# A change to a kernel

A Trainium2 kernel in raw Bass. Each change is traced through the code before it is run; then its result is given, and at the end why.

## The inputs

From the reference program:

~~~python
D_MODEL = 1024
BATCH = 1
SEQ = 512
DEPTH = 1
GRID_W = 64
CTX_LEN = 256
ATTN_HEADS = 4
ATTN_QK_DIM = 64
ATTN_V_DIM = 2 * ATTN_QK_DIM
ATTN_WIDTH = ATTN_HEADS * ATTN_V_DIM
QKV_WIDTH = 3 * ATTN_WIDTH
AXIS_DIM = ATTN_QK_DIM // 2
ROPE_THETA = 10000.0
Q_BLOCK = 128
POOL_WIDTH = D_MODEL - ATTN_WIDTH
POOL_WINDOWS = (2, 4, 8, 16)
N_POOL_GROUPS = len(POOL_WINDOWS)
POOL_GROUP = POOL_WIDTH // N_POOL_GROUPS
IN_WIDTH = QKV_WIDTH + POOL_WIDTH
N_EXPERTS = 64
TOP_K = 8
N_GROUPS = 8
TOPK_GROUPS = 4
EXPERT_DIM = 256
SHARED_DIM = 256
ROUTED_SCALE = 2.5
EXPERT_BLOCK = 256
EPS = 1e-6
kernel_name = "hybrid_diffattn_pool_moe_dit_layer"
_drawn_inputs = setup_inputs
def setup_inputs(seed: int = 0) -> dict:
    key = jax.random.key(seed)
    ks = jax.random.split(key, 32)
    f32 = jnp.float32
    L, D, E, F, FS = DEPTH, D_MODEL, N_EXPERTS, EXPERT_DIM, SHARED_DIM
    def nrm(k, shape, scale=1.0):
        return jax.random.normal(k, shape, f32) * scale
    def gain(k, shape, s=0.05):
        return 1.0 + s * jax.random.normal(k, shape, f32)
    return {
        "x": nrm(ks[0], (BATCH, SEQ, D)),
        "c": nrm(ks[1], (BATCH, D)),
        "ctx": nrm(ks[2], (BATCH, CTX_LEN, D)),
        "c_ctx": nrm(ks[3], (D,)),
        "w_ada": nrm(ks[4], (L, D, 6 * D), D ** -0.5),
        "b_ada": nrm(ks[5], (L, 6 * D), 0.01),
        "g_pre_mix": gain(ks[6], (L, D)),
        "g_post_mix": gain(ks[7], (L, D)),
        "g_pre_ffn": gain(ks[8], (L, D)),
        "g_post_ffn": gain(ks[9], (L, D)),
        "w_in": nrm(ks[10], (L, D, IN_WIDTH), D ** -0.5),
        "lambda_q1": nrm(ks[11], (L, ATTN_QK_DIM), 0.1),
        "lambda_k1": nrm(ks[12], (L, ATTN_QK_DIM), 0.1),
        "lambda_q2": nrm(ks[13], (L, ATTN_QK_DIM), 0.1),
        "lambda_k2": nrm(ks[14], (L, ATTN_QK_DIM), 0.1),
        "g_subln": gain(ks[15], (L, ATTN_V_DIM)),
        "w_pool": nrm(ks[16], (L, N_POOL_GROUPS, POOL_GROUP, POOL_GROUP), POOL_GROUP ** -0.5),
        "b_pool": nrm(ks[17], (L, POOL_WIDTH), 0.01),
        "pool_scale": gain(ks[18], (L, POOL_WIDTH), 0.1),
        "w_out": nrm(ks[19], (L, D, D), D ** -0.5),
        "w_router": nrm(ks[20], (L, D, E), D ** -0.5),
        "router_bias": nrm(ks[21], (L, E), 0.01),
        "w_e_gate": nrm(ks[22], (L, E, D, F), D ** -0.5),
        "w_e_up": nrm(ks[23], (L, E, D, F), D ** -0.5),
        "w_e_down": nrm(ks[24], (L, E, F, D), F ** -0.5),
        "w_sh_gate": nrm(ks[25], (L, D, FS), D ** -0.5),
        "w_sh_up": nrm(ks[26], (L, D, FS), D ** -0.5),
        "w_sh_down": nrm(ks[27], (L, FS, D), FS ** -0.5),
    }
def setup_inputs(seed=0):
    import zlib
    import numpy as np
    out = dict(_drawn_inputs(seed))
    spreads = {}
    factors = {}
    for name, (base, spread) in spreads.items():
        noise = np.random.default_rng([zlib.crc32(name.encode()), seed]).standard_normal(out[name].shape)
        drawn = base * np.exp(spread * noise) if base else spread * noise
        out[name] = __import__('jax').numpy.asarray(drawn.astype(out[name].dtype))
    for name, factor in factors.items():
        out[name] = (out[name] * factor).astype(out[name].dtype)
    return out
~~~

## The kernel

This version passes the check below. Parts that the changes do not touch are left out, as marked.

~~~python
from contextlib import ExitStack
import concourse.bass as bass
import numpy as np
from concourse import mybir
F32 = mybir.dt.float32
F32R = mybir.dt.float32r
I32 = mybir.dt.int32
U32 = mybir.dt.uint32
ALU = mybir.AluOpType
ACT = mybir.ActivationFunctionType
AX = mybir.AxisListType.X
P = 128
D = 1024
KD = D // P
T = 512
NT = T // P
CTX = 256
NC_ = CTX // P
KEYS = CTX + T
NKEY = KEYS // P
HEADS = 4
E = 64
# ... lines 23 to 45 left out
C_ID = 0
# ... lines 47 to 89 left out
def build(nc, a, hbuf, sums, out):
    with ExitStack() as ctx:
        def sb(name, shape, dt=F32):
            return ctx.enter_context(nc.sbuf_tensor(name, shape, dt))
        def sem(name):
            return ctx.enter_context(nc.semaphore(name))
        xres = sb("xres", [P, NT, D])
        cst = sb("cst", [P, NCONST])
        rows = sb("rows", [P, 4096])
        vec = sb("vec", [P, 192])
# ... lines 100 to 104 left out
        sidx = sb("sidx", [P, 2], I32)
        slot_w = sb("slot_w", [P, PAIRS + 4])
        xg0 = sb("xg0", [P, D])
        brow = sb("brow", [P, E])
        counts = sb("counts", [P, 5, E])
# ... lines 110 to 118 left out
        with ExitStack() as second:
# ... lines 120 to 123 left out
            xg1 = sb2("xg1", [P, D])
        with ExitStack() as third:
            def sb3(name, shape, dt=F32):
                return third.enter_context(nc.sbuf_tensor(name, shape, dt))
            acc = sb3("acc", [P, 2, NT, D])
            fscr = sb3("fscr", [P, D])
        psum = ctx.enter_context(nc.psum_tensor("psum", [P, 4096], F32))
        pp = [psum[:, 1024 * i:1024 * i + 1024] for i in range(4)]
        lamv = lamtab[:, 0:256].rearrange("p (i n) -> p i n", i=4)
        tab = lamtab[0:1, 0:P + 16].bitcast(I32)
        ident = cst[:, C_ID:C_ID + P]
        ones = cst[:, C_ONE:C_ONE + P]
        w_in = ring[:, 8192:24576].rearrange("p (k n) -> p k n", k=KD)
        wa = [r.rearrange("p (k n) -> p k n", k=2)
# ... lines 138 to 143 left out
        xn = rows[:, :].rearrange("p (b k q) -> p b k q", b=4, k=KD)
        hxT = actT[:, 0:4096].rearrange("p (k t) -> p k t", k=KD)
        hcT = actT[:, 4096:6144].rearrange("p (k t) -> p k t", k=KD)
# ... lines 147 to 155 left out
        e12 = [ring[:, c0:c0 + 2 * KEYS].rearrange("p (s n) -> p s n", s=2) for c0 in (20480, 6144, 7680)]
# ... lines 157 to 166 left out
        arow = rows[:, :].rearrange("p (r n) -> p r n", r=4)
# ... lines 168 to 178 left out
        mx = actT[:, 6104:6108].rearrange("p (b s) -> p b s", b=2)
        gsub8 = actT[:, 6038:6039]
        wk = kept[:, 864:896]
        e8 = kept[:, 896:928]
        posm = kept[:, 512:768].rearrange("p (c e) -> p c e", c=NT)
        p8 = kept[:, 768:800]
        sblk = kept[:, 800:832]
        slo = kept[:, 832:864]
        nslo = kept[:, 928:960]
        pick = [r.rearrange("p (k q) -> p k q", k=TOPK) for r in (xres[:, 0, :], rows[:, 0:1024], xres[:, 3, :], xg0[:])]
        place2 = [r.rearrange("p (k v b) -> p k v b", k=TOPK, v=2) for r in (xres[:, 1, :], rows[:, 1024:2048])]
        weq = heads[:, 3072:5120].rearrange("p (c k e) -> p c k e", c=NT, k=TOPK)
        slot_g = cst[:, C_TRI:C_TRI + 4 * (PAIRS + 4)].bitcast(I32)
        vraw = rows[:, 1024:1024 + 2 * PAIRS]
        xg = [xg0[:], xg1[:]]
        xT = xres[:, 0:2, :].rearrange("p b (k q) -> p b k q", k=KD)
        ysb = xres[:, 2:4, :]
        cur_d = rows[:, 0:2048].rearrange("p (j n) -> p j n", j=FJ)
        ysh = [rope[:, 0:1024], xres[:, 2, :], xres[:, 3, :], rows[:, 0:1024]]
        x1b = wring[:, 5 * EW:5 * EW + NT * D].rearrange("p (t n) -> p t n", t=NT)
        sg_sh = rows[:, 2048:2304]
        hmid_sh = rows[:, 2304:2560]
        hT_sh = rows[:, 2560:3072].rearrange("p (b j q) -> p b j q", b=2, j=FJ)
        sg = rows[:, 2048:2304]
        hmid = rows[:, 2304:2560]
# ... lines 204 to 209 stand in the diff
        ssq = vec[:, 88:94]
        rstd = vec[:, 94:100]
        gsub = vec[:, 100:101]
        bpool = vec[:, 101:105]
        pscale = vec[:, 105:109]
        dots = vec[:, 109:111]
        lam = vec[:, 111:112]
        ossq = vec[:, 120:136]
        orst = vec[:, 136:152]
        yssq = vec[:, 152:156]
        yrst = vec[:, 156:160]
        hssq = vec[:, 160:164]
        hrst = vec[:, 164:168]
        fssq = vec[:, 168:172]
        frst = vec[:, 172:176]
        btab = vec[:, 176:180]
        rsum = vec[:, 180:184]
        srow = vec[:, 184:186]
        s_c = sem("c_loaded")
        s_cst = sem("identity_loaded")
# ... lines 230 to 239 stand in the diff
        s_brow = sem("b_ada_loaded")
        s_part = [sem(f"ada_half_row_added{i}") for i in range(2)]
        s_ad2 = sem("ada_shift_scale")
        s_ad0 = sem("ada_bank_cleared")
        s_ad2d = sem("ada_shift_scale_kept")
        s_dots = sem("lambda_dots")
        s_grow = [sem(f"gain_row_loaded{i}") for i in range(3)]
        s_wout = sem("w_out_loaded")
        s_wpool = sem("w_pool_loaded")
        s_wr = sem("router_loaded")
        s_rb = sem("router_bias_loaded")
        s_wg = [sem(f"gate_up_loaded{i}") for i in range(NB)]
        s_wd = [sem(f"down_loaded{i}") for i in range(NB)]
        s_w = sem("gate_up_arrived")
        s_wdn = sem("down_arrived")
        s_hst = [sem(f"h_stored{i}") for i in range(2)]
        s_out = sem("out_stored")
        s_silc = sem("silu_c")
        s_sq = sem("tile_rms")
        s_xn = sem("tile_normalised")
        s_tp = sem("tile_transposed")
        s_tev = sem("tile_evacuated")
        s_adc = sem("ada_columns")
        s_mod = sem("modulated")
        s_ip = sem("in_projection")
        s_ipe = sem("in_projection_evacuated")
# ... lines 266 to 303 left out
        s_tab = sem("block_table")
        s_gi = sem("gather_indices_set")
        s_si = sem("scatter_indices_set")
# ... lines 307 to 313 left out
        s_gt = [sem(f"gathered{i}") for i in range(2)]
# ... lines 315 to 324 left out
        s_yev = sem("down_evacuated")
        s_scat = sem("scattered")
        s_routed = sem("all_scattered")
        s_zero = sem("zeros_ready")
        s_sum0 = sem("sums_cleared")
        s_yin = [[sem(f"sums{j}_loaded{i}") for j in range(2)] for i in range(NT)]
        s_comb = sem("sums_added")
        s_last = sem("last_tile_stored")
        s_mixed = [sem(f"mixed_rows_stored{i}") for i in range(NT)]
        s_frs = sem("final_rms")
        s_fin = sem("final_ready")
        s_pgo = sem("pool_passed")
        s_ca = sem("act_order")
        s_cd = sem("dve_order")
        block = ctx.enter_context(nc.Block())
        NSMALL = 8
        HALF_ROWS = (4, 6, 7, 9, 11, 12, 14, 16)
        UNITS = NT * HEADS
        OUT_POOL = [(j, n) for j in range(HEADS, KD) for n in range(2)]
        def kp(w, n):
            return w.rearrange("(p k) n -> p k n", k=n)
        @block.sync
        def _(sp):
            wada = kp(a["w_ada"][0], KD)
            sp.dma_start(ctx_in, a["ctx"].rearrange("b (c p) d -> p (b c) d", p=P)).then_inc(s_ctx, 16)
# ... lines 350 to 358 stand in the diff
                for i in range(2):
                    if k == 0:
                        sp.wait_ge(s_ad2, 1)
                    else:
                        sp.wait_ge(s_part[i], k)
                    sp.dma_start(wrow[i], wada[:, k, 2 * D + 2048 * i:2 * D + 2048 * i + 2048])\
                      .then_inc(s_wrow[i], 16)
                if k == 0:
                    sp.wait_ge(s_pz, 1)
                    sp.dma_start(part[0:1, :], a["b_ada"][0:1, 2 * D:6 * D]).then_inc(s_brow, 16)
            for i, name in enumerate(("g_post_mix", "g_pre_ffn", "g_post_ffn")):
                sp.wait_ge(s_part[i // 2], KD)
                sp.dma_start(grow[:, i, :], a[name].to_broadcast([P, D])).then_inc(s_grow[i], 16)
            sp.wait_ge(s_ip, 22)
            sp.dma_start(w_out, a["w_out"][0].rearrange("(j p) n -> p j n", p=P)).then_inc(s_wout, 16)
            sp.dma_start(w_r, kp(a["w_router"][0], KD)).then_inc(s_wr, 16)
            sp.dma_start(brow[:], a["router_bias"].to_broadcast([P, E])).then_inc(s_rb, 16)
            def load_gate_up(n):
                srcs = ((a["w_e_gate"][0, n - 1], a["w_e_up"][0, n - 1]) if n else (a["w_sh_gate"][0], a["w_sh_up"][0]))
                for u, src in enumerate(srcs):
                    o = (n % NB) * EW + u * CW
                    sp.dma_start(wring[:, o:o + CW], src.rearrange("(p k) f -> p (k f)", k=KD)).then_inc(s_wg[n % NB], 16)
            def load_down(n):
                src = a["w_e_down"][0, n - 1] if n else a["w_sh_down"][0]
                o = (n % NB) * EW + 2 * CW
                sp.dma_start(wring[:, o:o + CW], src.rearrange("(p j) n -> p (j n)", j=FJ)).then_inc(s_wd[n % NB], 16)
# ... lines 385 to 408 left out
            arrived(0)
            sp.wait_ge(s_oe, UNITS)
            load(1)
            for t in range(NT):
                if t == NT - 1:
                    sp.wait_ge(s_y, NT)
                    load(2)
                sp.wait_ge(s_x1, t + 1)
                sp.dma_start(out[0, t * P:(t + 1) * P, :], xres[:, t, :]).then_inc(s_mixed[t], 16)
                sp.wait_ge(s_h, t + 1)
                sp.dma_start(hbuf[t * P:(t + 1) * P, :], y1[:, t % 2, :]).then_inc(s_hst[t % 2], 16)
            for i in range(2):
                sp.wait_ge(s_hst[i], 16 * NT // 2)
            sp.wait_ge(s_htp, NT)
            load(3)
            sp.wait_ge(s_lg, NT)
            load(4)
            for n in range(1, 3):
                arrived(n)
            sp.wait_ge(s_wkr, 1)
            load(5)
            arrived(3)
            for n in range(NB, NE):
                gate_up_arrived(n - 2)
                if n > NB:
# ... lines 434 to 440 stand in the diff
                    sp.wait_ge(s_gu, last_gate_up_of(n - NB))
                load_gate_up(n)
                if n == NB + 1:
                    sp.wait_ge(s_dn, NT)
                if n > NB + 1:
                    sp.wait_ge(s_dn, last_down_of(n - 1 - NB))
                if n > NB:
                    load_down(n - 1)
            gate_up_arrived(NE - 2)
            down_arrived(NE - 3)
            sp.wait_ge(s_dn, last_down_of(NE - 1 - NB))
            load_down(NE - 1)
            down_arrived(NE - 2)
            arrived(NE - 1)
            sp.wait_ge(s_dn, last_down_of(NE - NB))
            for t in range(ADDED, NT):
                sp.wait_ge(s_mixed[t], 16)
                sp.dma_start(x1b[:, t, :], out[0, t * P:(t + 1) * P, :]).then_inc(s_x1b, 16)
            sp.wait_ge(s_routed, 1)
            for t in range(NT):
                sp.dma_start(acc[:, 0, t, :], sums[t * P:(t + 1) * P, :]).then_inc(s_yin[t][0], 16)
            for t in range(ADDED, NT):
                sp.wait_ge(s_fin, t + 1)
                sp.dma_start(out[0, t * P:(t + 1) * P, :], acc[:, 0, t, :]).then_inc(s_last, 16)
            sp.wait_ge(s_last, 16 * (NT - ADDED))
            sp.wait_ge(s_out, 16 * ADDED)
        @block.gpsimd
        def _(pool):
# ... lines 469 to 477 left out
            pool.wait_ge(s_mod, 2 * KD)
# ... lines 479 to 485 left out
            pool.wait_ge(s_ip, 22)
            pool.memset(zeros, 0.0).then_inc(s_zero, 1)
            hrows = hbuf.rearrange("t (h n) -> (t h) n", h=4)
            def gather(p, q, set_by):
                pool.wait_ge(s_gi, set_by)
                pool.sem_inc(s_pgo, 1)
                for s in range(4):
                    pool.indirect_dma_start(xg[q][:, 256 * s:256 * s + 256], None, hrows,
                                            bass.IndirectOffsetOnAxis(gidx[:, q, s:s + 1].bitcast(U32), 0),
                                            bounds_check=4 * T - 1, oob_is_err=False).then_inc(s_gt[q], 16)
            def scatter(p, q, rows_of_pair, indices_set):
                pool.wait_ge(s_si, indices_set)
                pool.sem_inc(s_pgo, 1)
                pool.indirect_dma_start(sums, bass.IndirectOffsetOnAxis(sidx[:, q:q + 1].bitcast(U32), 0),
                                        rows_of_pair, None, bounds_check=2 * T - 1, oob_is_err=False,
                                        compute_op=ALU.add).then_inc(s_scat, 16)
            def score_of_selected(t):
                pool.wait_ge(s_e8, t + 1)
                pool.tensor_tensor(weq[:, t], weq[:, t], sct[:, t:t + 1, :].to_broadcast([P, TOPK, E]), ALU.mult)\
                    .then_inc(s_wq, 1)
            for t in range(NT):
                score_of_selected(t)
            pool.wait_ge(s_htp, NT)
            for i in range(2):
                pool.wait_ge(s_hst[i], 16 * NT // 2)
            pool.wait_ge(s_tm, NT)
            gather(0, 0, 1)
            pool.wait_ge(s_sh_st[0], 16)
            gather(1, 1, 1)
# ... lines 515 to 525 stand in the diff
                    pool.wait_ge(s_scat, n_landed)
                    scatter(i + (q - 2), q, ysb[:, q], i + (q + 1))
            turns = pool.snap((pairs + 1) // 2)
            n_landed = pool.snap(turns * 32 + 16)
            pool.wait_ge(s_scat, n_landed)
            n_set = pool.snap(turns * 2 + 1)
            scatter(turns * 2 - 2, 0, ysb[:, 0], n_set)
            n_landed = pool.snap(turns * 32 + 32)
            pool.wait_ge(s_scat, n_landed)
            n_set = pool.snap(turns * 2 + 2)
            scatter(turns * 2 - 1, 1, ysb[:, 1], n_set)
            n_landed = pool.snap(turns * 32 + 48)
            pool.wait_ge(s_scat, n_landed)
            pool.sem_inc(s_routed, 1)
            for t in range(ADDED):
                pool.wait_ge(s_mixed[t], 16)
                pool.wait_ge(s_fin, t + 1)
                pool.dma_start(out[0, t * P:(t + 1) * P, :], acc[:, 0, t, :], accum_op=ALU.add).then_inc(s_out, 16)
            n_gathered = pool.snap(turns * 64 + 64)
            for q in range(2):
                pool.wait_ge(s_gt[q], n_gathered)
        @block.scalar
        def _(act):
            order = [0]
            def then(ins):
                order[0] += 1
                ins.then_inc(s_ca, 1)
                act.wait_ge(s_ca, order[0])
# ... lines 554 to 567 stand in the diff
            act.wait_ge(s_cst, 16)
            act.activation(rstd, ssq, ACT.Sqrt, scale=1.0 / D, bias=cst[:, C_EPS:C_EPS + 1]).then_inc(s_sq, 1)
            def keep_turned(t):
                act.wait_ge(s_tp, t + 1)
                dst = hcT[:, :, t * P:(t + 1) * P] if t < NC_ else hxT[:, :, (t - NC_) * P:(t - NC_ + 1) * P]
                act.copy(dst, pp[t % 2][:, :].rearrange("p (k t) -> p k t", k=KD)).then_inc(s_tev, 1)
            for t in range(NC_ + NT):
                keep_turned(t)
            for n in range(22):
                bank = pp[(n % 4) // 2][:, 512 * (n % 2):512 * (n % 2) + 512]
                act.wait_ge(s_ip, n + 1)
                if n < 4:
                    act.copy(kT[:, n, 0:CTX], bank[:, 0:CTX]).then_inc(s_ipe, 1)
                elif n < 12:
                    if n >= 6:
                        act.wait_ge(s_rope, n - 5)
                    act.copy(raw[:, n % 2, :], bank).then_inc(s_ipe, 1)
                elif n < 16:
                    act.copy(pT[:, n - 12, :], bank).then_inc(s_ipe, 1)
                else:
                    act.copy(vv[:, n - 16, :], bank).then_inc(s_ipe, 1)
                if n in HALF_ROWS:
                    k = HALF_ROWS.index(n)
                    act.wait_ge(s_wrow[1], 16 * (k + 1))
                    act.activation(wrow[1], wrow[1], ACT.Copy, scale=sc2[:, k, 0:1]).then_inc(s_pmul, 1)
            act.wait_ge(s_dots, 1)
            then(act.activation(dots, dots, ACT.Exp))
            act.sem_inc(s_sq, 1)
            def exponentials(u, s):
# ... lines 597 to 600 left out
                c0 = 2 * KEYS * (u % 2) + KEYS * s
                act.activation(e12[u % 3][:, s, :], psum[:, c0:c0 + KEYS], ACT.Exp, bias=nmx[:, u % 2, s:s + 1],
                               scale=SCALE, accum_out=lsum[:, u, s:s + 1]).then_inc(s_exp, 1)
            def keep_probabilities(u):
# ... lines 605 to 607 left out
                act.copy(aT[:, u % 2].rearrange("p (b c) q -> p b (c q)", b=2),
# ... lines 609 to 639 left out
            def y_rms(t):
                act.wait_ge(s_y, t + 1)
                then(act.activation(junk, pp[t % 2], ACT.Square, accum_out=yssq[:, t:t + 1]))
                act.activation(yrst[:, t:t + 1], yssq[:, t:t + 1], ACT.Sqrt, scale=1.0 / D,
                               bias=cst[:, C_EPS:C_EPS + 1]).then_inc(s_yrs, 1)
            def h_rms(t):
                act.wait_ge(s_x1, t + 1)
                then(act.activation(junk, xres[:, t, :], ACT.Square, accum_out=hssq[:, t:t + 1]))
                act.activation(hrst[:, t:t + 1], hssq[:, t:t + 1], ACT.Sqrt, scale=1.0 / D,
                               bias=cst[:, C_EPS:C_EPS + 1]).then_inc(s_hrs, 1)
            def keep_h_turned(t):
                act.wait_ge(s_htp, t + 1)
                act.copy(hTt[t], pp[3].rearrange("p (k t) -> p k t", k=KD)).then_inc(s_hte0, 1)
# ... lines 653 to 655 left out
            def table_of(func):
                then(act.activation(vec[:, 188:189], cst[:, C_EPS:C_EPS + 1], func))
# ... lines 658 to 662 left out
            def shared_keep(n):
                act.wait_ge(s_ht, n + 1)
                if n >= 2:
                    act.wait_ge(s_dn, n - 1)
                act.copy(hT_sh[:, n % 2], pp[1][:, 512:512 + F].rearrange("p (j q) -> p j q", j=FJ)).then_inc(s_hte, 1)
            def shared_rows(n):
                act.wait_ge(s_dn, n + 1)
                if n == 1:
                    act.wait_ge(s_mixed[2], 16)
                if n == 2:
                    act.wait_ge(s_tm, NT)
                act.copy(ysh[n], pp[3 if n == 2 else 0]).then_inc(s_yev, 1)
                act.wait_ge(s_yev, n + 1)
                act.dma_start(sums[n * P:(n + 1) * P, :], ysh[n]).then_inc(s_sh_st[n], 16)
# ... lines 677 to 689 left out
            def copy_down(e, w0):
                act.wait_ge(s_wdn, e + 2)
                for j in range(FJ):
                    act.copy(cur_d[:, j, :], wring[:, bass.ds(w0 + j * D, D)]).then_inc(s_cdn, 1)
            def gather_index(p, q):
                act.wait_ge(s_xte, p - 1)
                act.copy(gidx[:, q, :], slot_g[:, bass.ds((p + 1) * 4, 4)]).then_inc(s_gi, 1)
            def scatter_index(p, q):
                act.copy(sidx[:, q:q + 1], slot_idx[:, bass.ds(p + 1, 1)]).then_inc(s_si, 1)
# ... lines 699 to 712 left out
            keep_h_turned(1)
            table_of(ACT.Exp)
            logit_exponentials(1)
            table_of(ACT.Sqrt)
            keep_h_turned(2)
            y_rms(3)
            h_rms(3)
            table_of(ACT.Exp)
            logit_exponentials(2)
            table_of(ACT.Silu)
            act.wait_ge(s_h, NT)
            shared_silu(0)
            keep_h_turned(3)
            table_of(ACT.Exp)
            logit_exponentials(3)
            table_of(ACT.Silu)
            shared_silu(1)
            shared_keep(0)
            shared_silu(2)
            shared_keep(1)
            place_distances(2)
            shared_rows(0)
            pick_places(2)
            place_distances(3)
            pick_places(3)
# ... lines 738 to 744 stand in the diff
            pairs = act.snap((nb + 1) // 2)
            def keep_y(n, q, scattered):
                act.wait_ge(s_dn, n)
                act.wait_ge(s_scat, scattered)
                act.copy(ysb[:, q], pp[q]).then_inc(s_yev, 1)
            def open_pass(p, q):
                gather_index(p + 2, q)
                w = down_weights(p)
                act.wait_ge(s_gu, p + (NT + 1))
                act.activation(sg, pp[2][:, 512 * q:512 * q + F], ACT.Silu).then_inc(s_sil, 1)
                return w
            def close_pass(p, q, w):
                keep_y(p + (NT + 1), 1 - q, p * 16 + 16)
# ... lines 758 to 765 stand in the diff
            act.sem_inc(s_yev, 1)
            scatter_index(-1, 1)
            copy_down(*w)
            w = open_pass(1, 1)
            close_pass(1, 1, w)
            with act.Fori(2, pairs, 2) as i:
                for q in range(2):
                    w = open_pass(i + q, q)
                    close_pass(i + q, q, w)
            turns = act.snap((pairs + 1) // 2)
            n_down = act.snap(turns * 2 + (NT + 1))
            n_scattered = act.snap(turns * 32 + 16)
            keep_y(n_down, 1, n_scattered)
            scatter_index(turns * 2 - 1, 1)
            table_of(ACT.Sqrt)
            act.wait_ge(s_routed, 1)
            for t in range(NT):
                act.dma_start(acc[:, 1, t, :], sums[T + t * P:T + (t + 1) * P, :]).then_inc(s_yin[t][1], 16)
            for t in range(NT):
                act.wait_ge(s_comb, t + 1)
                then(act.activation(fscr[:], acc[:, 0, t, :], ACT.Square, accum_out=fssq[:, t:t + 1]))
                act.activation(frst[:, t:t + 1], fssq[:, t:t + 1], ACT.Sqrt, scale=1.0 / D,
                               bias=cst[:, C_EPS:C_EPS + 1]).then_inc(s_frs, 1)
# ... lines 789 to 800 stand in the diff
                return last
            def turn(t):
                pe.wait_ge(s_xn, t + 1)
                if t >= 2:
                    pe.wait_ge(s_tev, t - 1)
                for k in range(KD):
                    turned = pe.transpose(pp[t % 2][:, k * P:(k + 1) * P], xn[:, t % 4, k, :], ident)
# ... lines 808 to 814 stand in the diff
            for k in range(4):
# ... lines 816 to 835 stand in the diff
                        i = n - 16
                        l = hcT[:, k, i * P:(i + 1) * P] if i < NC_ else hxT[:, k, (i - NC_) * P:(i - NC_ + 1) * P]
                        o, r = bank, w_in[:, k, 1024:1536]
                    last = pe.matmul(o, l, r, start=(k == 0), stop=(k == KD - 1))
                last.then_inc(s_ip, 1)
            def pool_products():
                pe.wait_ge(s_wpool, 16)
                for g in range(4):
                    pe.wait_ge(s_pd, g + 1)
                    pe.matmul(pp[2 + g // 2][:, 512 * (g % 2):512 * (g % 2) + 512], wpool[:, g, :], pT[:, g, :],
                              start=True, stop=True).then_inc(s_pm, 1)
            def modulation_rows():
                pe.wait_ge(s_small, 16 * NSMALL)
                pe.wait_ge(s_poolout, 4)
                for cc in range(8):
                    if cc % 4 == 0:
                        pe.wait_ge(s_part[cc // 4], KD)
                    if cc >= 2:
                        pe.wait_ge(s_adre, cc - 1)
                    pe.matmul(pp[3][:, 512 * (cc % 2):512 * (cc % 2) + 512], ones, part[:, 512 * cc:512 * cc + 512],
                              start=True, stop=True).then_inc(s_adr, 1)
            def scores(u):
                if u == 0:
                    pe.wait_ge(s_rope, 8)
                    pe.wait_ge(s_ipe, 22)
# ... lines 861 to 865 left out
                for s, c0, n in ((0, 0, 512), (1, 0, 256), (1, 256, 512), (0, 512, 256)):
                    o0 = 2 * KEYS * (u % 2) + KEYS * s + c0
                    if (s, c0) == (0, 512):
                        pe.wait_ge(s_scs, u + 1)
                    last = pe.matmul(psum[:, o0:o0 + n], qT[64 * s:64 * s + 64, h, t * P:(t + 1) * P],
                                     kT[64 * s:64 * s + 64, h, c0:c0 + n], start=True, stop=True)
                    if (s, c0) == (1, 0):
                        last.then_inc(s_scs, 1)
                last.then_inc(s_sc, 1)
            def turn_probabilities(u):
# ... lines 876 to 880 left out
                for c in (3, 4, 5, 0, 1, 2):
# ... lines 882 to 884 left out
                    last = pe.transpose(pp[3][:, o0:o0 + P], e12[u % 3][:, 0, c * P:(c + 1) * P], ident)
# ... lines 886 to 898 left out
            def turn_heads(t):
# ... lines 900 to 904 left out
                for h in range(HEADS):
                    o0 = 512 * (t % 2) + h * P
                    last = pe.transpose(pp[2][:, o0:o0 + P], oall[:, t, h, :], ident)
# ... lines 908 to 916 left out
            def turn_h(t):
# ... lines 918 to 922 left out
                for k in range(KD):
                    last = pe.transpose(pp[3][:, k * P:(k + 1) * P],
                                        y1[:, t % 2, k:D:KD], ident)
# ... lines 926 to 937 left out
            for k in range(1, UNITS + 2):
# ... lines 939 to 942 left out
                elif k == UNITS - 1:
# ... lines 944 to 982 left out
            def table_rows():
                pe.wait_ge(s_bt, 1)
                pe.matmul(pp[1][0:1, 0:P], btab[:, 0:1], ident, start=True, stop=True).then_inc(s_btr, 1)
# ... lines 986 to 1014 left out
            def shared_hidden(n):
                pe.wait_ge(s_hm, n + 1)
                if n:
                    pe.wait_ge(s_hte, n)
                for j in range(FJ):
                    last = pe.transpose(pp[1][:, 512 + j * P:512 + (j + 1) * P], hmid_sh[:, j:F:FJ], ident)
                last.then_inc(s_ht, 2 if n == NT - 1 else 1)
            def shared_down(n):
                pe.wait_ge(s_hte, n + 1)
                if n == 2:
                    pe.wait_ge(s_raw, 1)
                elif n:
                    pe.wait_ge(s_yev, min(n, 2))
                o = pp[3 if n == 2 else 0]
                pe.wait_ge(s_wdn, 1)
                w = wring[:, 2 * CW:3 * CW].rearrange("p (j n) -> p j n", j=FJ)
                for m in range(2):
                    for j in range(FJ):
                        last = pe.matmul(o[:, 512 * m:512 * m + 512], hT_sh[:, n % 2, j, :],
                                         w[:, j, 512 * m:512 * m + 512], start=(j == 0), stop=(j == FJ - 1))
                last.then_inc(s_dn, 2 if n == NT - 1 else 1)
# ... lines 1036 to 1050 left out
            def down(copied, q, e, w0):
                pe.wait_ge(s_wdn, e + 2)
                for j in range(FJ):
                    pe.wait_ge(s_cdn, copied + j)
                    for m in range(2):
                        for g in range(2):
                            last = pe.matmul(pp[q][SUB * g:SUB * g + SUB, 512 * m:512 * m + 512],
                                             hTb[:, j, SUB * g:SUB * g + SUB],
                                             cur_d[:, j, 512 * m:512 * m + 512] if g else
                                             wring[:, bass.ds(w0 + (2 * CW + j * D + 512 * m), 512)],
                                             start=(j == 0), stop=(j == FJ - 1))
                last.then_inc(s_dn, 1)
            def turn_hidden(q):
                for j in range(FJ):
                    last = pe.transpose(pp[3][:, 512 * q + j * P:512 * q + (j + 1) * P], hmid[:, j:F:FJ], ident)
                last.then_inc(s_ht, 1)
            shared_gate_up(0, range(KD))
            shared_gate_up(1, range(0, 2))
            turn_h(3)
            shared_gate_up(1, range(2, 4))
            logits(3)
            shared_gate_up(1, range(4, KD))
            shared_hidden(0)
            shared_gate_up(2, range(0, 3))
            ranks()
            shared_gate_up(2, range(3, KD))
            shared_hidden(1)
            shared_down(0)
            shared_gate_up(3, range(0, 3))
            slot_table(0)
            shared_gate_up(3, range(3, 4))
            shared_hidden(2)
            slot_table(1)
            slot_table(2)
            table_rows()
            slot_table(3)
            shared_gate_up(3, range(4, 5))
            quarters()
# ... lines 1089 to 1094 stand in the diff
            def open_pass(p, q, w):
                pe.wait_ge(s_xte, p + 1)
                pe.wait_ge(s_w, w[0] + 2)
                gate_up(p, q, w[1])
            def full_pass(p, q, before, w):
                pe.wait_ge(s_hm, p + NT)
                turn_hidden(1 - q)
                open_pass(p, q, w)
                pe.wait_ge(s_hte, p + NT)
                pe.wait_ge(s_yev, p + (NT - 1))
                down(p * 2 + 1, 1 - q, *before)
# ... lines 1106 to 1113 stand in the diff
            with pe.Fori(2, pairs, 2) as i:
                before = weights_of(i - 1)
                w = weights_of(i)
                full_pass(i, 0, before, w)
                w1 = weights_of(i + 1)
                full_pass(i + 1, 1, w, w1)
            turns = pe.snap((pairs + 1) // 2)
            n_down = pe.snap(turns * 2 + NT)
            pe.wait_ge(s_hm, n_down)
            turn_hidden(1)
            pe.wait_ge(s_hte, n_down)
            n_kept = pe.snap(turns * 2 + (NT - 1))
            pe.wait_ge(s_yev, n_kept)
            down(turns * 4 + 1, 1, *weights_of(turns * 2 - 1))
        @block.vector
        def _(dve):
            order = [0]
            def then(ins):
                order[0] += 1
                ins.then_inc(s_cd, 1)
                dve.wait_ge(s_cd, order[0])
            dve.memset(pp[2][:, 0:512], 0.0).then_inc(s_ad0, 1)
            dve.wait_ge(s_sq, 1)
            then(dve.reciprocal(rstd, rstd))
            for t in range(NC_ + NT):
# ... lines 1139 to 1149 stand in the diff
                then(dve.tensor_tensor(modc[:, r].rearrange("p (h k) s -> p h k s", h=2), turned,
                                       bcol[:, r, :].rearrange("p (h k s) -> p h k s", h=2, s=1)
                                       .to_broadcast([P, 2, 4, 2]), ALU.add))
            then(dve.scalar_tensor_tensor(modc[:, 1], modc[:, 1], 1.0,
                                          gcol.rearrange("p (k s) -> p k s", s=1).to_broadcast([P, KD, 2]),
                                          ALU.add, ALU.mult))
            dve.wait_ge(s_tev, NC_ + NT)
            for s, x in ((1, hcT), (0, hxT)):
                for k in range(KD):
                    dve.tensor_scalar(x[:, k, :], x[:, k, :], modc[:, 1, k, s:s + 1], modc[:, 0, k, s:s + 1],
                                      ALU.mult, ALU.add).then_inc(s_mod, 1)
            dve.wait_ge(s_mod, 2 * KD)
            mask = [(i + 16) % 32 for i in range(32)]
            cos, sin = rope[:, 0:T], rope[:, T:2 * T]
            dve.wait_ge(s_rot, 16)
            def add_half_row(k):
                if k == 0:
                    dve.wait_ge(s_brow, 16)
                else:
                    dve.wait_ge(s_part[0], k)
                dve.wait_ge(s_wrow[0], 16 * (k + 1))
                dve.scalar_tensor_tensor(part[:, 0:2048], wrow[0], sc2[:, k, 0:1], part[:, 0:2048],
                                         ALU.mult, ALU.add).then_inc(s_part[0], 1)
            for n in range(4, 12):
                h = (n - 4) % HEADS
                dst = qT[:, h, :] if n < 8 else kT[:, h, CTX:]
                r = raw[:, n % 2, :]
                dve.wait_ge(s_ipe, n + 1)
# ... lines 1178 to 1189 left out
            for g, w in enumerate(WINDOWS):
                p = pT[:, g, :]
                dve.wait_ge(s_ipe, 13 + g)
# ... lines 1193 to 1214 left out
            def keep_modulation_row(cc):
                dve.wait_ge(s_adr, cc + 1)
                dst = rows[:, 512 * cc:512 * cc + 512]
                src = pp[3][:, 512 * (cc % 2):512 * (cc % 2) + 512]
                r, c0 = cc // 2, 512 * (cc % 2)
                if r != 1 and c0 == 0:
                    dve.wait_ge(s_grow[max(r - 1, 0)], 16)
                if r == 1:
                    last = dve.tensor_copy(dst, src)
                elif r == 2:
                    last = dve.scalar_tensor_tensor(dst, src, 1.0, grow[:, 1, c0:c0 + 512], ALU.add, ALU.mult)
                else:
                    last = dve.tensor_tensor(dst, src, grow[:, 0 if r == 0 else 2, c0:c0 + 512], ALU.mult)
# ... lines 1228 to 1272 left out
            def score_maxima(u):
                c0 = 2 * KEYS * (u % 2)
# ... lines 1275 to 1277 left out
                then(dve.tensor_reduce(mx[:, u % 2], psum[:, c0:c0 + 2 * KEYS].rearrange("p (s n) -> p s n", s=2), AX, ALU.max))
# ... lines 1279 to 1290 left out
            def mix_into_x(t):
# ... lines 1292 to 1297 left out
                then(dve.scalar_tensor_tensor(y, pp[t % 2], yrst[:, t:t + 1], arow[:, 0], ALU.mult, ALU.mult))
                dve.sem_inc(s_yk, 1)
                dve.tensor_tensor(xres[:, t, :], xres[:, t, :], y, ALU.add).then_inc(s_x1, 1)
            def expert_input(t):
# ... lines 1302 to 1304 left out
                then(dve.scalar_tensor_tensor(h, xres[:, t, :], hrst[:, t:t + 1], arow[:, 2], ALU.mult, ALU.mult))
                dve.tensor_tensor(h, h, arow[:, 1], ALU.add).then_inc(s_h, 1)
# ... lines 1307 to 1350 left out
            nblk, cum, cnt, own, done = (counts[:, i, :] for i in range(5))
# ... lines 1352 to 1377 left out
            def block_table():
# ... lines 1379 to 1386 left out
                dve.sem_inc(s_tab, 1)
            def onehots(c):
# ... lines 1389 to 1392 left out
                def row(c0, n):
                    return cst[:, c0:c0 + n].rearrange("p (a n) -> p a n", a=1).to_broadcast([P, TOPK, n])
# ... lines 1395 to 1419 left out
            dve.tensor_scalar(slot_g[:, n:n + 12], ident[:, 0:12], 0.0, 4 * FAR, ALU.mult, ALU.add)
# ... lines 1421 to 1432 left out
            def turn_block(q, gathered):
                dve.wait_ge(s_gt[q], gathered)
# ... lines 1435 to 1441 left out
            pairs = dve.snap((nb + 1) // 2)
            with dve.Fori(0, pairs, 2) as i:
# ... lines 1444 to 1461 left out
            def finish(t):
# ... lines 1463 to 1465 left out
                last = dve.scalar_tensor_tensor(y, y, frst[:, t:t + 1], arow[:, 3], ALU.mult, ALU.mult)
# ... lines 1467 to 1476 left out
_INS = ["x", "c", "ctx", "c_ctx", "w_ada", "b_ada", "g_pre_mix", "g_post_mix", "g_pre_ffn", "g_post_ffn", "w_in",
        "lambda_q1", "lambda_k1", "lambda_q2", "lambda_k2", "g_subln", "w_pool", "b_pool", "pool_scale", "w_out",
        "w_router", "router_bias", "w_e_gate", "w_e_up", "w_e_down", "w_sh_gate", "w_sh_up", "w_sh_down"]
def kernel(**inputs):
# ... lines 1481 to 1491 left out
    out = nc.dram_tensor("out_y", (1, T, D), F32, kind="ExternalOutput").ap()
    hbuf = nc.dram_tensor("h_rows", (T, D), F32, kind="Internal").ap()
    sums = nc.dram_tensor("expert_sums", (2 * T, D), F32, kind="Internal").ap()
# ... lines 1495 to 1497 left out
~~~

## The check

Each version is built for the chip and then run in the instruction-level simulator with its race detector on. The run must end, and the outputs must be finite and agree with the reference within bounds. A version can fail by a data race, a semaphore race, a deadlock, NaN or inf, wrong values, a read of memory that it has not written, or a refusal by the build. The simulator fills memory that was never written with NaN and refuses most reads of bytes that still belong to an earlier tile. The race detector takes semaphore waits and drains, with what follows from them, as order. Queue order serves between TensorE's matmuls and transposes, except in the row-tile case below; on another engine it does not order a compute instruction's write after an earlier compute instruction's read, whatever the distance. It also counts as data races, when nothing orders them, two engines on one PSUM bank and 32-partition quadrant, reads included; two matmuls from different row tiles of one tiling mode into one bank and quadrant; and two Pool instructions in which different Q7 cores both read or both write the same 16 partitions, the cores being counted from each operand's start partition. A wait on an engine's compute instruction covers its earlier compute instructions. Most reads of SBUF or PSUM bytes last written under another tensor's name are refused, padding included.

## Change 1, to the kernel above

~~~diff
--- before.py
+++ after.py
@@ -204,6 +204,8 @@
         hTb = rows[:, 2560:2816].rearrange("p (j q) -> p j q", j=FJ)
         sc2 = vec[:, 0:16].rearrange("p (k s) -> p k s", s=2)
         c2 = vec[:, 16:32].rearrange("p (s k) -> p s k", s=2)
+        gbrow = counts[0:3 * KD].rearrange("p a e -> p (a e)")[:, 0:P]
+        gbcol = vec[:, 32:56]
         gcol = vec[:, 32:40]
         bcol = vec[:, 40:56].rearrange("p (r k) -> p r k", r=2)
         modc = vec[:, 56:88].rearrange("p (r k s) -> p r k s", r=2, s=2)
@@ -230,10 +232,12 @@
         s_rot = sem("rotation_loaded")
         s_small = sem("small_loaded")
         s_gb = sem("pre_mix_columns_loaded")
+        s_gbt = sem("pre_mix_columns_turned")
+        s_gbk = sem("pre_mix_columns_kept")
         s_x = sem("x_loaded")
         s_ctx = sem("ctx_loaded")
         s_wa = [sem(f"ada_row_loaded{i}") for i in range(KD)]
-        s_win = [sem(f"w_in_{n}_loaded") for n in ("k", "q", "pool", "v")]
+        s_win = [sem(f"w_in_{n}_loaded") for n in ("k", "q", "pool", "v", "k_later_rows")]
         s_wrow = [sem(f"ada_half_row_loaded{i}") for i in range(2)]
         s_pz = sem("ada_sums_cleared")
         s_pmul = sem("ada_half_row_times_silu")
@@ -350,9 +354,13 @@
             sp.dma_start(xres[:], a["x"].rearrange("b (c p) d -> p (b c) d", p=P)).then_inc(s_x, 16)
             for k in range(KD):
                 sp.dma_start(wa[k // 2][:, k % 2, :], wada[:, k, 0:2 * D]).then_inc(s_wa[k], 16)
-            win = kp(a["w_in"][0], KD)
+            win = a["w_in"][0].rearrange("(k p) n -> p k n", k=KD)
             for i, c0 in enumerate((512, 0, 1536, 1024)):
-                sp.dma_start(w_in[:, :, c0:c0 + 512], win[:, :, c0:c0 + 512]).then_inc(s_win[i], 16)
+                if i:
+                    sp.dma_start(w_in[:, :, c0:c0 + 512], win[:, :, c0:c0 + 512]).then_inc(s_win[i], 16)
+                else:
+                    sp.dma_start(w_in[:, 0:4, c0:c0 + 512], win[:, 0:4, c0:c0 + 512]).then_inc(s_win[0], 16)
+                    sp.dma_start(w_in[:, 4:KD, c0:c0 + 512], win[:, 4:KD, c0:c0 + 512]).then_inc(s_win[4], 16)
             sp.wait_ge(s_tp, NC_ + NT)
             sp.dma_start(wpool, a["w_pool"][0].rearrange("g c e -> c g e")).then_inc(s_wpool, 16)
             for k in range(KD):
@@ -434,7 +442,6 @@
                     down_arrived(n - 3)
                 if n == NB:
                     sp.wait_ge(s_gu, NT)
-                    sp.wait_ge(s_gt[0], 64)
                 else:
                     if n == NB + 1:
                         sp.wait_ge(s_tab, 1)
@@ -515,11 +522,16 @@
             pool.wait_ge(s_sum0, 16)
             pool.wait_ge(s_adre, 8)
             scatter(-3, 0, arow[:, 3], 1)
+            for p in range(2):
+                gather(p + 2, p, p + 2)
+                pool.wait_ge(s_scat, 16 * p + 16)
+                scatter(p - 2, p, arow[:, 3], p + 1)
             for t in range(NT):
                 pool.wait_ge(s_sh_st[t], 16)
+            pool.wait_ge(s_tab, 1)
             nb = pool.value_load(ntab[0:1, 0:1], min_val=E, max_val=MAXB - 1)
             pairs = pool.snap((nb + 1) // 2)
-            with pool.Fori(0, pairs, 2) as i:
+            with pool.Fori(2, pairs, 2) as i:
                 for q in range(2):
                     gather(i + (q + 2), q, i + (q + 2))
                     n_landed = pool.snap(i * 16 + (16 * q + 16))
@@ -554,14 +566,16 @@
             act.dma_start(c2[:, 0, :], a["c"][0].rearrange("(p k) -> p k", k=KD)).then_inc(s_c, 16)
             act.dma_start(c2[:, 1, :], a["c_ctx"].rearrange("(p k) -> p k", k=KD)).then_inc(s_c, 16)
             act.dma_start(cst[:, 0:FIRST], a["consts"][:, 0:FIRST]).then_inc(s_cst, 16)
-            act.dma_start(gcol, a["g_pre_mix"][0].rearrange("(p k) -> p k", k=KD)).then_inc(s_gb, 16)
-            act.dma_start(bcol, a["b_ada"][0, 0:2 * D].rearrange("(r p k) -> p r k", r=2, k=KD)).then_inc(s_gb, 16)
+            act.dma_start(gbrow[0:KD, :], a["g_pre_mix"][0].rearrange("(k q) -> k q", k=KD)).then_inc(s_gb, 16)
+            act.dma_start(gbrow[KD:3 * KD, :], a["b_ada"][0, 0:2 * D].rearrange("(k q) -> k q", k=2 * KD)).then_inc(s_gb, 16)
             act.wait_ge(s_c, 32)
             act.activation(sc2.rearrange("p k s -> p s k"), c2, ACT.Silu).then_inc(s_silc, 1)
             for t in range(NC_ + NT):
                 if t == 0:
                     act.wait_ge(s_ctx, 16)
                 if t == NC_:
+                    act.wait_ge(s_gbt, 1)
+                    act.copy(gbcol, pp[3][:, 512:512 + 3 * KD]).then_inc(s_gbk, 1)
                     act.wait_ge(s_x, 16)
                 src = ctx_in[:, t, :] if t < NC_ else xres[:, t - NC_, :]
                 then(act.activation(actT[:, 0:D], src, ACT.Square, accum_out=ssq[:, t:t + 1]))
@@ -738,7 +752,9 @@
             shared_keep(2)
             shared_silu(3)
             shared_rows(1)
+            shared_keep(3)
             shared_rows(2)
+            shared_rows(3)
             act.wait_ge(s_idx, 1)
             act.wait_ge(s_tab, 1)
             nb = act.value_load(ntab[0:1, 0:1], min_val=E, max_val=MAXB - 1)
@@ -758,8 +774,6 @@
                 scatter_index(p - 1, 1 - q)
                 copy_down(*w)
             w = open_pass(0, 0)
-            shared_keep(3)
-            shared_rows(3)
             act.sem_inc(s_cdn, FJ)
             for n in range(1, NT):
                 act.wait_ge(s_sh_st[n], 16)
@@ -789,12 +803,14 @@
         @block.tensor
         def _(pe):
             pe.wait_ge(s_cst, 16)
+            pe.wait_ge(s_gb, 32)
+            pe.transpose(pp[3][:, 512:512 + 3 * KD], gbrow, ident[0:3 * KD, 0:3 * KD]).then_inc(s_gbt, 1)
             pe.wait_ge(s_silc, 1)
             def ada_rows(kk):
                 pe.wait_ge(s_wa[kk], 16)
                 if kk == 0:
                     pe.wait_ge(s_ad0, 1)
-                cols = wa[kk // 2][:, kk % 2, :].rearrange("p (r q h k) -> p r h k q", r=2, h=2, k=4)
+                cols = wa[kk // 2][:, kk % 2, :].rearrange("p (r h k q) -> p r h k q", r=2, h=2, k=4)
                 for n in range(4):
                     last = pe.matmul(pp[2][32 * n:32 * n + 2, 0:512].rearrange("s (k q) -> s k q", k=4), sc2[:, kk, :],
                                      cols[:, n // 2, n % 2], start=(kk == 0), stop=(kk == KD - 1))
@@ -808,7 +824,7 @@
                 turned.then_inc(s_tp, 1)
             for kk in range(KD):
                 last = ada_rows(kk)
-                for t in {3: (0,), 4: (1, 2), 5: (3,), 6: (4, 5)}.get(kk, ()):
+                for t in {2: (0,), 3: (1, 2), 4: (3,), 5: (4,), 6: (5,)}.get(kk, ()):
                     turn(t)
             last.then_inc(s_ad2, 1)
             pe.wait_ge(s_ad2d, 1)
@@ -816,20 +832,26 @@
                 last = pe.transpose(pp[3][:, k * P:(k + 1) * P], ada2[:, k * P:(k + 1) * P], ident)
             last.then_inc(s_adc, 1)
             pe.wait_ge(s_tev, NC_ + NT)
-            for n in range(22):
+            for h in range(2):
+                pe.wait_ge(s_win[4 * h], 16)
+                for n in range(4):
+                    for k in range(4 * h, 4 * h + 4):
+                        if n == 0:
+                            pe.wait_ge(s_mod, k + 1)
+                        last = pe.matmul(pp[n // 2][:, 512 * (n % 2):512 * (n % 2) + CTX],
+                                         w_in[:, k, 512 + n * P:512 + (n + 1) * P], hcT[:, k, :],
+                                         start=(k == 0), stop=(k == KD - 1))
+                    if h:
+                        last.then_inc(s_ip, 1)
+            for n in range(4, 22):
                 bank = pp[(n % 4) // 2][:, 512 * (n % 2):512 * (n % 2) + 512]
-                if n in (0, 4, 12, 16):
+                if n in (4, 12, 16):
                     pe.wait_ge(s_win[(0, 4, 12, 16).index(n)], 16)
-                if n >= 4:
-                    pe.wait_ge(s_ipe, n - 3)
+                pe.wait_ge(s_ipe, n - 3)
                 for k in range(KD):
-                    if n == 0:
-                        pe.wait_ge(s_mod, k + 1)
-                    elif n == 4:
+                    if n == 4:
                         pe.wait_ge(s_mod, KD + k + 1)
-                    if n < 4:
-                        o, l, r = bank[:, 0:CTX], w_in[:, k, 512 + n * P:512 + (n + 1) * P], hcT[:, k, :]
-                    elif n < 16:
+                    if n < 16:
                         c0 = (n - 4) * P if n < 12 else 1536 + (n - 12) * P
                         o, l, r = bank, w_in[:, k, c0:c0 + P], hxT[:, k, :]
                     else:
@@ -1089,6 +1111,8 @@
             shared_gate_up(3, range(5, KD))
             shared_down(1)
             shared_down(2)
+            shared_hidden(3)
+            shared_down(3)
             pe.wait_ge(s_tab, 1)
             nb = pe.value_load(ntab[0:1, 0:1], min_val=E, max_val=MAXB - 1)
             pairs = pe.snap((nb + 1) // 2)
@@ -1106,8 +1130,6 @@
             w0 = weights_of(0)
             pe.wait_ge(s_hm, NT)
             open_pass(0, 0, w0)
-            shared_hidden(3)
-            shared_down(3)
             w1 = weights_of(1)
             pe.wait_ge(s_yev, NT - 1)
             full_pass(1, 1, w0, w1)
@@ -1139,11 +1161,11 @@
                 src = ctx_in[:, t, :] if t < NC_ else xres[:, t - NC_, :]
                 if t >= 4:
                     dve.wait_ge(s_tp, t - 3)
-                dve.tensor_scalar(xn[:, t % 4], src.rearrange("p (q k) -> p k q", k=KD), rstd[:, t:t + 1], None,
+                dve.tensor_scalar(xn[:, t % 4], src.rearrange("p (k q) -> p k q", k=KD), rstd[:, t:t + 1], None,
                                   ALU.mult).then_inc(s_xn, 1)
             dve.wait_ge(s_ad2, 1)
             dve.tensor_copy(ada2, pp[2][:, 0:512]).then_inc(s_ad2d, 1)
-            dve.wait_ge(s_gb, 32)
+            dve.wait_ge(s_gbk, 1)
             dve.wait_ge(s_adc, 1)
             for r in range(2):
                 turned = pp[3][:, 0:512].rearrange("p (k r h j) -> p r h k j", k=4, r=2, h=2)[:, r, :, :, 0:2]
~~~

### Trace

**Step 1, inventory in diff order.**
- Names: `gbrow` is partitions 0:24 of `counts`, first 128 columns; `gbcol` is `vec[:, 32:56]`, covering `gcol` and `bcol`.
- Semaphores: `s_gbt` and `s_gbk` are new; `s_win` has five entries.
- SP: `win` becomes `(k p) n`; the first column block is split into k 0:4 (`s_win[0]`) and 4:8 (`s_win[4]`); a wait on `s_gt[0]` before `load_gate_up(NB)` goes.
- Pool: the loop's first trip is peeled with source `arow[:, 3]`; the loop starts at 2; a wait on `s_tab` is added.
- ACT: row loads into `gbrow`; a copy of bank 7 to `gbcol`; `shared_keep(3)` and `shared_rows(3)` move earlier.
- PE: gain transpose to bank 7; `cols` relaid; tile turns earlier; K products split into halves; `shared_hidden(3)` and `shared_down(3)` move earlier.
- DVE: `xn` relaid; the wait becomes `s_gbk`.

**Step 2, the gain columns.** The DMAs write `gbrow[0:8]` and `gbrow[8:24]`, both incrementing `s_gb`. PE waits for 32, the full total, and for `s_cst`. The transpose has input [24,128], identity [24,24], output [128,24] at `pp[3][:, 512:536]`, fp32 in one bank. Column k is `g[128k+q]`; columns 8+8r+k are `b_ada[1024r+128k+q]`. That matches `gcol` at 32:40 and `bcol` as (r k) at 40:56. ACT reads bank 7 after `s_gbt`; DVE reads after `s_gbk`. The next printed PE writes to `pp[3]` go to 0:512, bank 6, so no other engine meets ACT in bank 7. DVE's printed uses of `counts` come after its wait on `s_gbk`, hence after PE's read. Whether lines 469 to 477 touch `counts` is left out.

**Step 3, can ACT stall at t = 2?** It waits for `s_gbt`. PE needs only `s_cst` and `s_gb`, both from DMAs that ACT issued beforehand, so the wait ends.

**Step 4, does every operand agree on the new model index?** `xn[:, b, k, q]` is x at 128k+q. After turning, `hxT[q, k, t]` holds that element. `w_in[p, k]` is row 128k+p, the same. For the modulation, output column r·1024+h·512+k·128+q is exactly `(r h k q)`; row 32(2r+h)+s of `pp[2]` keeps (k q). After transposition, column 128k+32(2r+h)+s is read as `(k r h j)` and stored at (h k) s, so modulation index 4h+k is the hidden chunk. The contraction over `c` keeps `(p k)` on both `c2` and `wada`. All are consistent, including the V products that use the same `hcT`, `hxT` and `w_in`.

**Step 5, earlier turns.** Turn 0 follows kk = 2; turns 1 and 2 follow kk = 3; 3, 4 and 5 follow kk = 4, 5 and 6. Turn 2 waits for `s_tev` 1, given by `keep_turned(0)` after `s_tp` 1. Turn 5 waits for 4, which comes from turn 3. DVE's t = 4 waits for `s_tp` 1. Could an evacuation overwrite a `wa` row still unread? The evacuations write `actT`. ACT's square scratch already uses `actT[:, 0:D]` with no wait on `s_wa`, and `rows` holds `xn`; the exact `wa` regions are in omitted lines. The printed waits order every printed access.

**Step 6, K products.** h = 0, n = 0 waits for `s_mod` 1 to 4; n = 1, 2, 3 reuse those chunks. h = 1 waits for `s_win[4]` and `s_mod` 5 to 8. DVE modulates `hcT` first, so 1 to 8 are its counts. The four open groups lie at columns 0, 512, 1024 and 1536, banks 0 to 3. The Trainium skill's PSUM page says that a first matmul clears bits only in its own bank and quadrants, so a group's start at k = 0 leaves the others alone. `s_ip` rises once per n in h = 1, to 4. The loop from 4 adds 18, giving 22 for SP and Pool. n = 4 waits for `s_ipe` 1, and its `s_win` index is still 1. ACT reads bank n only after its last product.

**Step 7, peeled Pool trip.** `scatter(-3)` brings `s_scat` to 16. p = 0: `s_gi` 2, `s_scat` 16, then the scatter brings 32. p = 1: `s_gi` 3, `s_scat` 32, then 48. Loop i = 2, q = 0 waits for 2·16+16 = 48 and `s_si` 3. With turns trips in the old counting, the end count is 32·turns+16, as the tail expects.

Could `s_gi` 3 wait on Pool? ACT sets it in `open_pass(1, 1)`, after waiting for shared stores that ACT issued itself. `close_pass(1)` then needs `s_scat` 32, which `scatter(-2)` supplies before `gather(3)`. The next trip needs 48; `scatter(-1)` needs `s_si` 2, set before `open_pass(1, 1)`. There is no cycle.

**Step 8, do the peeled scatters alter `sums` before the shared stores?** `scatter(-2)` uses the same untouched `sidx` column 0 as `scatter(-3)`, which already ran ahead of the waits for shared stores 1 to 3. `scatter(-1)` takes `slot_idx` column 0 after ACT has waited for shared stores 1 to 3. Block 0 uses column 1, so both belong to blocks before the first. The old source was a `ysb` not yet kept, so these entries had to select no row. `arow[:, 3]` is complete by `s_adre` 8 and lies at `rows` 3072:4096, beyond `cur_d` and `hT_sh`. ACT rewrites `sidx` column 0 only after `s_scat` 32, and column 1 only after 48. Real scatters begin in the loop, after all four `s_sh_st` waits.

**Step 9, moved shared tile.** PE order is down(1), down(2), hidden(3), down(3). hidden(3) needs `s_hm` 4 and `s_hte` 3. ACT's `shared_keep(3)` needs `s_ht` 4 (it reaches 5) and `s_dn` 2, so down(1) has read `hT_sh[:, 1]`. down(3) needs `s_hte` 4 and `s_yev` 2, so rows(1) has emptied `pp[0]`. It raises `s_dn` from 3 to 5. Then ACT keeps rows(2) from `pp[3]` and rows(3) from `pp[0]`.

`ysh[3]` is `rows[:, 0:1024]`, which is also `pick[1]`. Could `slot_table(1)` still be reading it? It precedes down(3) on PE, so `s_dn` covers it. `copy_down` overwrites `rows` 0:2048 only after `s_sh_st[3]`. `full_pass(1)` waits for `s_yev` 4 before writing `pp[0]`; the wait for 3 protects `pp[3]`. DVE's order around `s_hm` 4 is left out; no printed wait makes it need rows(2).

**Step 10, removed wait on `s_gt[0]`.** `load_gate_up(NB)` writes gate and up of slot 0. Their readers are the shared gate products, closed by `s_gu` NT. The down part is loaded after `s_dn` NT, and since the count jumps 3 to 5, that covers down(3). The gather writes `xg0`, a separate tensor. The added `s_tab` wait on Pool is met by `block_table`, which PE and ACT also await.

**Step 11, weighing.** No fault follows from the printed lines. The riskiest new access is ACT's earlier write of `ysh[3]` over `pick[1]`, closed by `act.wait_ge(s_dn, n + 1)` behind `slot_table(1)` on PE. What remains uncertain is the omitted DVE order and early uses of `counts`. The forecast is a pass.

Verdict before the run: it passes the check (chance of passing: 84 in 100).

### Result

The version passed the check. It also gave the right result on a Trainium2 chip.

## Why change 1 passed

A near version failed with a data race:

~~~text
RaceCondition: Single-core race (core 0)
WRITE(sidx) without proper synchronization with prior op READ(sidx) that updates scattered to 48, but this WRITE only waited on scattered >= 32.
Prior Instruction I-2029 :  PL DMACopy out=[dt.float32@expert_sums_set:[[1024, 1024], [1, 1024]]] in=[dt.float32@rows_set+3072:[[4096, 128], [1, 1024]], dt.uint32@sidx_set:[[2, 128], [1, 1]], R[Pool_val_1023_2027]] queue=qPoolDynamic mode=Copy oob_is_err=False cce_op=AluOpType.add single_packet=False ant_dge_precooked=False  update:S[scattered]+=16
[cut]
~~~

From that version to this one:

~~~diff
--- before.py
+++ after.py
@@ -526,5 +526,5 @@
                 gather(p + 2, p, p + 2)
                 pool.wait_ge(s_scat, 16 * p + 16)
-                scatter(p - 2, 0, arow[:, 3], 1)
+                scatter(p - 2, p, arow[:, 3], p + 1)
             for t in range(NT):
                 pool.wait_ge(s_sh_st[t], 16)
~~~

The easiest place to break is the peeled Pool trip. Each of its scatters reads its indices from a column of `sidx`, and ACT refills those columns. `scatter(-3)` and `scatter(-2)` read column 0 and raise `s_scat` to 16 and 32. `scatter(-1)` runs with p = 1, reads column 1 and raises it to 48.

ACT's `close_pass(1, 1, w)` waits in `keep_y` for `p * 16 + 16` = 32, then `scatter_index(0, 0)` writes column 0. The next write of column 1, in the pass with p = 2, waits for 48. So `scatter(p - 2, p, arow[:, 3], p + 1)` pairs each column with the count that ACT awaits. `p + 1` = 2 also holds the scatter until `scatter_index(-1, 1)` has filled column 1.

The near version had `scatter(p - 2, 0, arow[:, 3], 1)`, so its third scatter read column 0. The message names that read of `sidx` from element 0, which "updates scattered to 48", against a WRITE that "only waited on scattered >= 32". The printed part does not name the writing instruction; likely it is the copy in `scatter_index(0, 0)`. The deciding rule comes from the message and the check: an engine's compute write must wait for the completion of the earlier DMA read of the same bytes. The DMA page of the Trainium skill likewise makes the full semaphore increment the sign of completion.

The trace in hindsight. The forecast was right. Step 8 decided it: "column 0 only after `s_scat` 32, and column 1 only after 48" recounts correctly; in the near version ACT still waits for 32, but column 0 is read until 48. Step 7's counts (16, 32, 48, then a loop wait of 48 and `s_si` 3) also hold. Step 11 ranked `ysh[3]` over `pick[1]` as riskiest; the near run shows the `sidx` column was the closer danger. Steps 2, 5, 8 and 9 rested partly on left-out lines: other uses of `counts`, the regions of `wa`, entries that "had to select no row", and the body of `slot_table` with DVE's order. The pass settles these for the simulator's checks, and the chip run gave the right result.

To carry over. When a loop's first trip is peeled around an asynchronous indirect DMA, list for every DMA the index column it reads and the count it raises, then check that the next writer of that same column waits for that count, directly or through another engine that has waited for it.
